# Rebalancing of DMA queues and load order, a new head order for the first output-projection columns, and a bridging matmul before the later column groups

A Trainium2 kernel in Tile, reviewed for correctness before it was run.

## The reference

~~~python
import jax, jax.numpy as jnp
from jax import lax
import numpy as np
D_MODEL = 2048
BATCH = 1
SEQ = 512
DEPTH = 1
D_MIX = D_MODEL
ROPE_THETA = 10000.0
RMS_EPS = 1e-6
NEG_INF = -1e30
TINY = 1e-30
Q_BLOCK = 128
WIDTH_A = D_MIX // 2
HEAD_DIM_A = 128
N_HEADS_A = WIDTH_A // HEAD_DIM_A
N_KV_A = 2
GROUP_A = N_HEADS_A // N_KV_A
KV_A = N_KV_A * HEAD_DIM_A
CMP_BLOCK = 32
CMP_STRIDE = 16
CMP_HIDDEN = 256
SEL_BLOCK = 64
SEL_TOPK = 16
SEL_Q_CHUNK = 32
WIN_A = 512
FORCE_SCORE = 1e4
WIDTH_B = D_MIX - WIDTH_A
HEAD_DIM_B = 64
N_HEADS_B = WIDTH_B // HEAD_DIM_B
N_KV_B = 2
GROUP_B = N_HEADS_B // N_KV_B
KV_B = N_KV_B * HEAD_DIM_B
WIN_B = 128
IN_SIZES = (WIDTH_A, KV_A, KV_A, KV_A, KV_A, KV_A, KV_A, WIDTH_A, 3 * N_HEADS_A,
            WIDTH_B, KV_B, KV_B, WIDTH_B)
D_IN = 2 * WIDTH_A + 6 * KV_A + 3 * N_HEADS_A + 2 * WIDTH_B + 2 * KV_B
kernel_name = 'nsa_swa_sink_hybrid_block'
def _rmsnorm(x, g):
    xf = x.astype(jnp.float32)
    y = xf * lax.rsqrt(jnp.mean(xf * xf, axis=-1, keepdims=True) + RMS_EPS)
    return (y * g.astype(jnp.float32)).astype(x.dtype)
def _heads(t, n, d):
    return t.reshape(t.shape[0], t.shape[1], n, d)
def _rope(x):
    S, d = x.shape[1], x.shape[-1]
    inv = ROPE_THETA ** (-jnp.arange(0, d, 2, dtype=jnp.float32) / d)
    ang = jnp.arange(S, dtype=jnp.float32)[:, None] * inv[None, :]
    cos = jnp.cos(ang)[None, :, None, :]
    sin = jnp.sin(ang)[None, :, None, :]
    xf = x.astype(jnp.float32)
    x1, x2 = xf[..., : d // 2], xf[..., d // 2:]
    return jnp.concatenate([x1 * cos - x2 * sin, x2 * cos + x1 * sin], axis=-1).astype(x.dtype)
def _masked_softmax(s, mask, sink=None):
    s = jnp.where(mask, s.astype(jnp.float32), NEG_INF)
    m = jnp.max(s, axis=-1, keepdims=True)
    if sink is not None:
        m = jnp.maximum(m, sink)
    e = jnp.where(mask, jnp.exp(s - m), 0.0)
    denom = jnp.sum(e, axis=-1, keepdims=True)
    if sink is not None:
        denom = denom + jnp.exp(sink - m)
    return e / jnp.maximum(denom, TINY)
def _compress(kv, pos_emb, w1, w2):
    B, S, Hkv, D = kv.shape
    n_c = (S - CMP_BLOCK) // CMP_STRIDE + 1
    idx = jnp.arange(n_c)[:, None] * CMP_STRIDE + jnp.arange(CMP_BLOCK)[None, :]
    blocks = kv[:, idx] + pos_emb[None, None, :, None, :].astype(kv.dtype)
    flat = blocks.transpose(0, 1, 3, 2, 4).reshape(B, n_c, Hkv, CMP_BLOCK * D)
    return jax.nn.silu(flat @ w1) @ w2
def _compressed_attention(q, kc, vc):
    S, D = q.shape[1], q.shape[-1]
    n_c = kc.shape[1]
    s = jnp.einsum('bskgd,bckd->bkgsc', q, kc) * (D ** -0.5)
    ends = jnp.arange(n_c) * CMP_STRIDE + CMP_BLOCK - 1
    mask = ends[None, :] <= jnp.arange(S)[:, None]
    p = _masked_softmax(s, mask)
    o = jnp.einsum('bkgsc,bckd->bskgd', p.astype(vc.dtype), vc)
    return o, p
def _select_blocks(p_cmp, S):
    n_c = p_cmp.shape[-1]
    n_sel = S // SEL_BLOCK
    c_start = np.arange(n_c) * CMP_STRIDE
    j_start = np.arange(n_sel) * SEL_BLOCK
    overlap = (c_start[:, None] < j_start[None, :] + SEL_BLOCK) & (c_start[:, None] + CMP_BLOCK > j_start[None, :])
    p_sel = jnp.einsum('bkgsc,cj->bksj', p_cmp, jnp.asarray(overlap, jnp.float32))
    t = jnp.arange(S)[:, None]
    j = jnp.arange(n_sel)[None, :]
    cur = t // SEL_BLOCK
    forced = (j == 0) | (j == cur) | (j == cur - 1)
    valid = j * SEL_BLOCK <= t
    score = jnp.where(forced, FORCE_SCORE, jnp.where(valid, p_sel, -1.0))
    _, idx = lax.top_k(score, min(SEL_TOPK, n_sel))
    return idx
def _selected_attention(q, k, v, idx):
    B, S, Hkv, G, D = q.shape
    K = idx.shape[-1]
    n_sel = S // SEL_BLOCK
    n_ch = S // SEL_Q_CHUNK
    kb = k.reshape(B, n_sel, SEL_BLOCK, Hkv, D).transpose(0, 3, 1, 2, 4)
    vb = v.reshape(B, n_sel, SEL_BLOCK, Hkv, D).transpose(0, 3, 1, 2, 4)
    gather = jax.vmap(jax.vmap(lambda blocks, i: blocks[i]))
    scale = D ** -0.5
    def chunk_fn(args):
        qc, ic, tc = args
        kg = gather(kb, ic)
        vg = gather(vb, ic)
        s = jnp.einsum('bckgd,bkcnld->bkgcnl', qc, kg) * scale
        tok = ic[..., None] * SEL_BLOCK + jnp.arange(SEL_BLOCK)
        mask = (tok <= tc[None, None, :, None, None])[:, :, None]
        C = qc.shape[1]
        p = _masked_softmax(s.reshape(B, Hkv, G, C, K * SEL_BLOCK), mask.reshape(B, Hkv, 1, C, K * SEL_BLOCK))
        p = p.reshape(B, Hkv, G, C, K, SEL_BLOCK)
        return jnp.einsum('bkgcnl,bkcnld->bckgd', p.astype(vg.dtype), vg)
    qs = jnp.moveaxis(q.reshape(B, n_ch, SEL_Q_CHUNK, Hkv, G, D), 1, 0)
    ids = jnp.moveaxis(idx.reshape(B, Hkv, n_ch, SEL_Q_CHUNK, K), 2, 0)
    ts = jnp.arange(S).reshape(n_ch, SEL_Q_CHUNK)
    o = lax.map(chunk_fn, (qs, ids, ts))
    return jnp.moveaxis(o, 0, 1).reshape(B, S, Hkv, G, D)
def _banded_attention(q, k, v, window, sink=None):
    B, S, Hkv, G, D = q.shape
    nq = S // Q_BLOCK
    kv_len = window + Q_BLOCK
    pad = ((0, 0), (window, 0), (0, 0), (0, 0))
    idx = jnp.arange(nq)[:, None] * Q_BLOCK + jnp.arange(kv_len)[None, :]
    kb = jnp.pad(k, pad)[:, idx]
    vb = jnp.pad(v, pad)[:, idx]
    qb = q.reshape(B, nq, Q_BLOCK, Hkv, G, D)
    s = jnp.einsum('bnqkgd,bnjkd->bnkgqj', qb, kb) * (D ** -0.5)
    key_pos = idx - window
    q_pos = jnp.arange(S).reshape(nq, Q_BLOCK)
    diff = q_pos[:, :, None] - key_pos[:, None, :]
    mask = ((diff >= 0) & (diff < window) & (key_pos[:, None, :] >= 0))[None, :, None, None]
    sink_b = None if sink is None else sink.astype(jnp.float32)[None, None, :, :, None, None]
    p = _masked_softmax(s, mask, sink_b)
    o = jnp.einsum('bnkgqj,bnjkd->bnqkgd', p.astype(vb.dtype), vb)
    return o.reshape(B, S, Hkv, G, D)
def setup_inputs(seed: int = 0) -> dict:
    key = jax.random.key(seed)
    ks = jax.random.split(key, 12)
    def nrm(k, shape, scale):
        return jax.random.normal(k, shape, jnp.float32) * scale
    flat_in = CMP_BLOCK * HEAD_DIM_A
    return {
        'x': nrm(ks[0], (BATCH, SEQ, D_MODEL), 1.0),
        'w_in': nrm(ks[1], (DEPTH, D_MODEL, D_IN), D_MODEL ** -0.5),
        'cmp_k_w1': nrm(ks[2], (DEPTH, flat_in, CMP_HIDDEN), flat_in ** -0.5),
        'cmp_k_w2': nrm(ks[3], (DEPTH, CMP_HIDDEN, HEAD_DIM_A), CMP_HIDDEN ** -0.5),
        'cmp_v_w1': nrm(ks[4], (DEPTH, flat_in, CMP_HIDDEN), flat_in ** -0.5),
        'cmp_v_w2': nrm(ks[5], (DEPTH, CMP_HIDDEN, HEAD_DIM_A), CMP_HIDDEN ** -0.5),
        'cmp_k_pos': nrm(ks[6], (DEPTH, CMP_BLOCK, HEAD_DIM_A), 0.1),
        'cmp_v_pos': nrm(ks[7], (DEPTH, CMP_BLOCK, HEAD_DIM_A), 0.1),
        'sinks': nrm(ks[8], (DEPTH, N_HEADS_B), 1.0),
        'w_out': nrm(ks[9], (DEPTH, D_MIX, D_MODEL), D_MIX ** -0.5),
        'norm_g': 1.0 + nrm(ks[10], (DEPTH, D_MODEL), 0.01),
        'final_g': 1.0 + nrm(ks[11], (D_MODEL,), 0.01),
    }
def reference(x, w_in, cmp_k_w1, cmp_k_w2, cmp_v_w1, cmp_v_w2, cmp_k_pos, cmp_v_pos, sinks, w_out, norm_g, final_g):
    B, S, _ = x.shape
    offsets = np.cumsum(IN_SIZES)[:-1].tolist()
    for l in range(DEPTH):
        h = _rmsnorm(x, norm_g[l])
        proj = h @ w_in[l]
        (qa, kca, vca, ksa, vsa, kwa, vwa, za, ga,
         qb, kb, vb, zb) = jnp.split(proj, offsets, axis=-1)
        qa = _rope(_heads(qa, N_HEADS_A, HEAD_DIM_A)).reshape(B, S, N_KV_A, GROUP_A, HEAD_DIM_A)
        kc = _compress(_rope(_heads(kca, N_KV_A, HEAD_DIM_A)), cmp_k_pos[l], cmp_k_w1[l], cmp_k_w2[l])
        vc = _compress(_heads(vca, N_KV_A, HEAD_DIM_A), cmp_v_pos[l], cmp_v_w1[l], cmp_v_w2[l])
        o_cmp, p_cmp = _compressed_attention(qa, kc, vc)
        sel_idx = _select_blocks(p_cmp, S)
        o_sel = _selected_attention(qa, _rope(_heads(ksa, N_KV_A, HEAD_DIM_A)), _heads(vsa, N_KV_A, HEAD_DIM_A), sel_idx)
        o_win = _banded_attention(qa, _rope(_heads(kwa, N_KV_A, HEAD_DIM_A)), _heads(vwa, N_KV_A, HEAD_DIM_A), WIN_A)
        gates = jax.nn.sigmoid(ga.astype(jnp.float32)).reshape(B, S, N_KV_A, GROUP_A, 3).astype(x.dtype)
        o_a = gates[..., 0:1] * o_cmp + gates[..., 1:2] * o_sel + gates[..., 2:3] * o_win
        y_a = o_a.reshape(B, S, WIDTH_A) * jax.nn.silu(za)
        qb = _rope(_heads(qb, N_HEADS_B, HEAD_DIM_B)).reshape(B, S, N_KV_B, GROUP_B, HEAD_DIM_B)
        o_b = _banded_attention(qb, _rope(_heads(kb, N_KV_B, HEAD_DIM_B)), _heads(vb, N_KV_B, HEAD_DIM_B),
                                WIN_B, sink=sinks[l].reshape(N_KV_B, GROUP_B))
        y_b = o_b.reshape(B, S, WIDTH_B) * jax.nn.silu(zb)
        x = x + jnp.concatenate([y_a, y_b], axis=-1) @ w_out[l]
    return _rmsnorm(x, final_g)
_drawn_inputs = setup_inputs
def setup_inputs(seed=0):
    import zlib
    import numpy as np
    out = dict(_drawn_inputs(seed))
    spreads = {}
    factors = {'cmp_k_w1': 2.782,
     'cmp_k_w2': 2.803,
     'cmp_k_pos': 8.0,
     'cmp_v_pos': 12.824,
     'sinks': 36.586,
     'norm_g': 8.0,
     'final_g': 33.758}
    for name, (base, spread) in spreads.items():
        noise = np.random.default_rng([zlib.crc32(name.encode()), seed]).standard_normal(out[name].shape)
        drawn = base * np.exp(spread * noise) if base else spread * noise
        out[name] = __import__('jax').numpy.asarray(drawn.astype(out[name].dtype))
    for name, factor in factors.items():
        out[name] = (out[name] * factor).astype(out[name].dtype)
    return out
~~~

## The kernel before

This version passed the check below.

Parts that the change does not touch are left out, as marked.

~~~python
from contextlib import ExitStack, contextmanager, nullcontext
import numpy as np
import concourse.bass as bass
import concourse.tile as tile
from concourse import mybir
from concourse.masks import make_identity
from concourse._compat import with_exitstack
F32 = mybir.dt.float32
F32R = mybir.dt.float32r
AF = mybir.ActivationFunctionType
ALU = mybir.AluOpType
AX = mybir.AxisListType
PSUM = bass.MemoryType.PSUM
P = 128
S = 512
D = 2048
KT = D // P
NQ = S // P
EPS = 1e-6
TINY = 1e-30
NEG = -1e30
SCALE_A = 128 ** -0.5
SCALE_B = 64 ** -0.5
CMP = 32
MOVING, EVEN, STILL = 0, 16, 32
WARM = 40
TAB_W = 512 + NQ * CMP + 256
@with_exitstack
def hybrid_block(ctx, tc, xT, xtm, w0, wv0, wv1, wz, wq, wo0, wos, cw1, cw2, cpos, e2, rope, tabs, sinks, gT, fg, out):
    nc = tc.nc
    pe, act, dve, pool = nc.tensor, nc.scalar, nc.vector, nc.gpsimd
    def sb(name, bufs=1, side=None):
        return tc.tile_pool(name=name, bufs=bufs, side=side)
    const = ctx.enter_context(sb("const"))
    wp = ctx.enter_context(sb("wp", bufs=3))
    ident = const.tile([P, P], F32, name="ident")
    make_identity(nc, ident)
    tab = const.tile([P, TAB_W], F32, name="tab")
    dmask = tab[:, 0:512]
    cmask = tab[:, 512:512 + NQ * CMP]
    bmask = tab[:, 512 + NQ * CMP:768 + NQ * CMP]
    small = const.tile([P, 8], F32, name="small")
    rstd, eps = small[:, 0:NQ], small[:, NQ:NQ + 1]
    rstdb = const.tile([P, S], F32, name="rstdb")
    gates = const.tile([P, NQ, 24], F32, name="gates")
    gt = const.tile([P, KT + 1], F32, name="gt")
    rowvalid = gt[:, KT:KT + 1]
    def dram(name, *shape):
        return tc.dram_tile(list(shape), F32, name=name)
    Kd = dram("Kd", 2, P, CMP + 1024)
    Vd = dram("Vd", 2, P, NQ - 1, 2, P)
    wd = dram("wd", 2, P, KT // 2, 256)
    yd = [dram(f"yd{h}", P, S) for h in range(16)]
    yw = [dram(f"yw{h}", 2, P, S) for h in range(8)]
    dve.memset(eps, EPS)
    act.activation(rstd[:, 0:1], eps, AF.Copy)
    last = {}
    raws = [0]
    def weights(tag):
        return (wk if tag == "raw3" else wp).tile([P, 1024], F32, name="raw", tag=tag, bufs=1)
    def raw():
        raws[0] += 1
        return weights(f"raw{raws[0] % 3}")
    def words(place):
        return [wp.tile([P, 1088], F32R, name=nm, tag=nm)[:, place:place + 1024] for nm in ("whi", "wlo")]
    def load_raw(src):
        rw = raw()
        last["dma"] = nc.sync.dma_start(rw, src).ins
        return rw
    def load_unit(src, width, opening=False, place=EVEN, after=None, after_lo=None, loaded=None):
        rw = loaded or raw()
        hi, lo = words(place)
        if loaded is None:
            last["dma"] = (nc.scalar if opening else nc.sync).dma_start(rw[:, :width], src).ins
        if opening:
            dve.tensor_copy(hi[:, :width], rw[:, :width])
        else:
            with tc.issue_after(after) if after else nullcontext():
                last["hi"] = act.activation(hi[:, :width], rw[:, :width], AF.Copy).ins
        with tc.issue_after(after_lo) if after_lo else nullcontext():
            last["lo"] = dve.tensor_tensor(out=lo[:, :width], in0=rw[:, :width], in1=hi[:, :width].bitcast(F32),
                                           op=ALU.subtract).ins
        return hi, lo
    edge = ctx.enter_context(sb("edge", side="right"))
    edge.tile([P, 8], F32, name="edge")
# ... lines 86 to 88 left out
    xh = xpool.tile([P, KT, S], F32R, name="xh")
    xl = xpool.tile([P, KT, S], F32R, name="xl")
    angles = xstack.enter_context(sb("angles", side="right"))
    cosA = angles.tile([P, S], F32, name="cosA")
    sinA = angles.tile([P, S], F32, name="sinA")
    cosB, sinB = cosA, sinA
    qf = xstack.enter_context(sb("qf", side="right"))
    recent = {}
    def mm3(ps, ah, al, bh, bl, first, last, go_on=False):
        pe.matmul(ps, ah, bh, start=first, stop=False, skip_group_check=go_on)
        pe.matmul(ps, ah, bl, start=False, stop=False, skip_group_check=go_on)
        recent["mm"] = pe.matmul(ps, al, bh, start=False, stop=last, skip_group_check=go_on).ins
    def rope_mul(t1, t2, ps, cos, sin):
        dve.tensor_tensor(out=t1, in0=ps, in1=cos, op=ALU.mult)
        dve.tensor_tensor(out=t2[0:64], in0=ps[64:128], in1=sin[64:128], op=ALU.mult)
# ... lines 104 to 108 left out
    psp = ctx.enter_context(tc.tile_pool(name="psp", bufs=2, space=PSUM, side="right"))
    ps0 = p0.enter_context(tc.tile_pool(name="ps0", bufs=1, space=PSUM))
    def tmp(name):
        return s0b.tile([P, S], F32, name=name, tag="tmp", bufs=5)
# ... lines 113 to 119 left out
    def split_x(k, xr):
# ... lines 121 to 125 left out
        else:
            sq = s0b.tile([P, S], F32, name="sq", tag="sq", bufs=1)
# ... lines 128 to 130 left out
    def bank(i):
        if i >= 6:
            return psp.tile([P, 512], F32, name="pj", tag="pj")
        return ps0.tile([P, 512], F32, name=f"bank{i}", tag=f"bank{i}")
    sqa = s0.tile([P, S], F32, name="sqa", tag="sqa")
    ones = s0.tile([P, P], F32, name="ones")
    dve.memset(ones, 1.0)
    still = s0.tile([P, P], mybir.dt.bfloat16, name="still")
# ... lines 139 to 172 left out
    pu = [yp.tile([P, 4, 256], F32R, name=f"pu{j}", tag=f"yp{j}") for j in range(8)]
    qw = [qf.tile([P, 8, 256], F32R, name=f"qw{e}") for e in range(2)]
# ... lines 175 to 182 left out
    def proj(src, parity=None, jobs=None, place=None):
        ps = place() if place else psp.tile([P, S], F32, name="pj", tag="pj")
# ... lines 185 to 198 left out
    def z_evac(ps):
        zr = wk.tile([P, S], F32, name="zr", tag="t2", bufs=1)
        st = wk.tile([P, S], F32, name="st", tag="st")
# ... lines 202 to 205 left out
    def q_rope(ps, cos, sin, t1=None):
        if t1 is None:
            t1 = wk.tile([P, S], F32, name="t1", tag="t1", bufs=1)
        t2 = wk.tile([P, S], F32, name="t2", tag="t2", bufs=1)
        rope_mul(t1, t2, ps, cos, sin)
        pool.tensor_tensor(out=t1, in0=t1, in1=t2, op=ALU.add)
        return t1
    def q_evac(ps, cos, sin):
        return q_split(q_rope(ps, cos, sin))
    def q_split(t1, engine=pool):
        qh = wk.tile([P, S], F32R, name="qh", tag="qh", bufs=1)
        ql = wk.tile([P, S], F32R, name="ql", tag="ql", bufs=1)
        last["qh"] = act.activation(qh, t1, AF.Copy).ins
        engine.tensor_tensor(out=ql, in0=t1, in1=qh.bitcast(F32), op=ALU.subtract)
        return qh, ql
    def y_pair(j):
        pair = yp.tile([P, 2, S], F32, name=f"yp{j}", tag=f"yp{j}")
        yt[2 * j], yt[2 * j + 1] = pair[:, 0, :], pair[:, 1, :]
    def finish(h, op, st):
        dst = yt[h] if yt[h] is not None else st
        dve.scalar_tensor_tensor(out=dst, in0=op, scalar=0.5, in1=st, op0=ALU.mult, op1=ALU.mult)
        if yt[h] is None:
            nc.sync.dma_start(yd[h], st)
    psB = ExitStack()
    pst = psB.enter_context(tc.tile_pool(name="pstB", bufs=2, space=PSUM, side="left"))
    psob = psB.enter_context(tc.tile_pool(name="psob", bufs=1, space=PSUM, side="left"))
    psb = ExitStack()
    pssb = psb.enter_context(tc.tile_pool(name="pssB", bufs=2, space=PSUM, side="right"))
    wks = ctx.enter_context(ExitStack())
    wk = wks.enter_context(sb("wk", bufs=2))
    wk.tile([P, 32], F32, name="space", tag="space", bufs=1)
# ... lines 237 to 239 left out
    def split_pt(tp):
        ph, pl = [wk.tile([P, S], F32R, name=nm, tag=nm)[:, 0:tp.shape[-1]] for nm in ("ph", "pl")]
        act.activation(ph, tp, AF.Copy)
        dve.tensor_tensor(out=pl, in0=tp, in1=ph.bitcast(F32), op=ALU.subtract)
        return ph, pl
    vbf = wb.tile([P, NQ, P], F32, name="vbf")
    sk = wb.tile([P, 5, 16], F32, name="sk")
    nc.sync.dma_start(sk[:, 0, :], sinks)
    act.activation(sk[:, 1, :], sk[:, 0, :], AF.Copy, scale=-1.0)
    KBH = wb.tile([P, 2, S], F32R, name="KBH")
    KBL = wb.tile([P, 2, S], F32R, name="KBL")
    VB = wb.tile([P, NQ, 2, P], F32R, name="VB")
    def build_k(t1, g):
        kd = wb.tile([P, S], F32, name="kd", tag="kd")
# ... lines 254 to 264 left out
    def qb_evac(ps, i):
        t1 = q_rope(ps, cosB, sinB)
        if i % 2:
            both = wk.tile([P, 2, S], F32R, name="qs", tag="raw3", bufs=1)
            where = [both[:, v, :] for v in range(2)]
        else:
            where = [wk.tile([P, S], F32R, name="qs", tag=f"q{w}", bufs=1) for w in "hl"]
# ... lines 272 to 281 left out
    def softmax_b(i, q2):
# ... lines 283 to 286 left out
        for part in range(2):
            sums = wk.tile([P, 3, 2, 2], F32, name="sums", tag="sums")
            mn, dn, ex = sums[:, 0], sums[:, 1], sums[:, 2]
            for e in range(2):
                qt = 2 * part + e
                tt = wb.tile([P, 2, 256], F32, name="ttb", tag="ttb", bufs=6)
# ... lines 293 to 295 left out
                sp = pssb.tile([P, 2, 256], F32, name="spb", tag="spb")
# ... lines 297 to 320 left out
    def attn_b(i, tts, st):
        g = i // 4
        op = psob.tile([P, NQ, 2, P], F32, name="opb", tag="opb")
        for kt in (0, 2, 3, 1):
            tp = pst.tile([P, S], F32, name="tp", tag="tp")
            nsl = 2 if kt < 3 else 1
            n = nsl * 256
            for s in range(nsl):
                c0 = 0 if (s == 1 or kt == 0) else P
                for v in range(2):
                    o = (2 * s + v) * P
                    pe.transpose(tp[:, o:o + P], tts[kt + s][:, v, c0:c0 + P], ident)
            ph, pl = [p.rearrange("p (q v c) -> p q v c", v=2, c=P) for p in split_pt(tp[:, 0:n])]
            for a in ((0, 1) if kt == 1 else (0,)):
                at = slice(a, a + (1 if kt == 1 else nsl))
                ot = slice(kt + at.start, kt + at.stop)
                pe.matmul(op[:, ot], VB[:, kt, g, :], ph[:, at], start=kt in (0, 2), stop=False)
                pe.matmul(op[:, ot], VB[:, kt, g, :], pl[:, at], start=False, stop=kt == 1)
        ob = wb.tile([P, S], F32, name="ob", tag="ob")
        oc = ob.rearrange("p (q c) -> p q c", c=P)
        for v in range(2):
            hs = slice(v * 64, v * 64 + 64)
            act.activation(oc[hs], op[64:128, :, v, :], AF.Copy)
            dve.tensor_tensor(out=oc[hs], in0=op[0:64, :, v, :], in1=oc[hs], op=ALU.add)
        finish(i, ob, st)
        store_words(i, st, ob.bitcast(F32R))
    def store_words(h, y, hi):
        act.activation(hi, y, AF.Copy)
        nc.sync.dma_start(yw[h][0], hi.bitcast(F32))
        less = wk.tile([P, S], F32R, name="less", tag="xr", bufs=1)
        act.activation(less, hi.bitcast(F32), AF.Copy, scale=-1.0)
        nc.sync.dma_start(yw[h][1], y)
        pool.dma_start(yw[h][1], less.bitcast(F32), accum_op=ALU.add)
    def rows(m):
        if m < 6:
            xr = rb.tile([P, 2, S], F32, name="rows", tag="rows")
        else:
            xr = wk.tile([P, 2, S], F32, name="rows", tag="raw3", bufs=1)
        with tc.issue_after(last["dma"]):
            nc.sync.dma_start(xr, xT[:, 2 * m:2 * m + 2, :])
        return xr
    def build(m, xr):
        two = wb.tile([P, 2, 256], F32, name="wf", tag="kd") if m < 6 else \
            wk.tile([P, 2, 256], F32, name="wf", tag="t1", bufs=1)
        words = [xf[nm, m] for nm in "puq"] + [[two[:, e].bitcast(F32R) for e in range(2)]]
        ge, go = [gt[:, 2 * m + e:2 * m + e + 1] for e in range(2)]
        a11, a21, a12, a22 = xr[:, 0, H0], xr[:, 0, H1], xr[:, 1, H0], xr[:, 1, H1]
        with tc.issue_after(last["lo"]), tc.issue_after(last["hi"]):
            act.activation(xr[:, 1, :], xr[:, 1, :], AF.Copy, scale=go)
# ... lines 370 to 373 left out
            for (hi, lo), src, scale in zip(words, (a11, a12, a21, a22), (1.0, -1.0, ge, 1.0)):
                act.activation(hi, src, AF.Copy, scale=scale)
                dve.scalar_tensor_tensor(out=lo, in0=src, scalar=scale, in1=hi.bitcast(F32), op0=ALU.mult,
                                         op1=ALU.subtract)
        with tc.issue_after(last["dma"]):
            nc.sync.dma_start(wd.rearrange("e p m c -> p e m c")[:, :, m], two)
    def tok_chunk(wsrc, ks, width, accs, u, shared, pair=None):
        hi, lo = pair or load_unit(wsrc[:, u], ks * width, place=MOVING)
        for j in range(ks):
            k = ks * u + j
            for t in range(NQ):
                ts = slice(t * P, (t + 1) * P)
                mm3(accs[t][:, 0:width], xh[:, k, ts], xl[:, k, ts], hi[:, j * width:(j + 1) * width],
                    lo[:, j * width:(j + 1) * width], k == 0 and not (shared and t % 2),
                    k == KT - 1 and (t % 2 == 1 or not shared))
    q1, z1 = proj(wz[1]), proj(wz[9])
    kb1 = wk.tile([P, S], F32, name="kb1", tag="xr", bufs=1)
    q_rope(acc0[0], cosB, sinB, kb1)
    q2 = qb_evac(acc0[2], 0)
    build_k(kb1, 0)
    vt = wk.tile([P, S], F32, name="vt", tag="t1", bufs=1)
    dve.tensor_tensor(out=vt, in0=acc0[1], in1=rstdb, op=ALU.mult)
    tp = pst.tile([P, S], F32, name="tp", tag="tp")
    for t in range(NQ):
        pe.transpose(tp[:, t * P:t * P + P], vt[:, t * P:t * P + P], ident)
    act.activation(vbf.rearrange("p a b -> p (a b)"), tp, AF.Copy)
    build_v()
    sts = [z_evac(acc0[3])]
    qn = qb_evac(q1, 1)
    sts.append(z_evac(z1))
    xr = None
    for i in range(8):
# ... lines 406 to 412 left out
        if i + 2 < 8:
            spare = (lambda: psob.tile([P, 2, S], F32, name="opb", tag="opb")[:, 0]) if i == 0 else None
            qn = qb_evac(proj(wz[i + 2], place=spare), i + 2)
        if i == 6:
            nc.sync.dma_start(cosA, rope[:, 0, :])
# ... lines 418 to 434 left out
    VH, VL = [kv.tile([P, NQ - 1, 2, P], F32R, name=f"V{e}") for e in "HL"]
    VF = kv.tile([P, 2, 2, 256], F32, name="VF")
    VC = [kv.tile([P, P], F32R, name=f"VC{g}") for g in range(2)]
    ahead = ExitStack()
    quarters = [ahead.enter_context(sb(f"ahead{e}", side="right")).tile([P, 1024], F32, name=f"ahead{e}") for e in range(2)]
    KH = KL = None
    pps = ExitStack()
    pp = pps.enter_context(sb("pp"))
    def v_evac(w, accs):
        other = [wk.tile([P, NQ, P], F32R, name="v1", tag=tag, bufs=1 + (w == 0)) for tag in (("ph", "pl"), ("xr", "t2"))[w]]
        vts = []
        for t in range(NQ):
            vt = VF[:, t // 2, w, :] if t % 2 else wk.tile([P, 256], F32, name="vt", tag=(("qh", "ql"), ("t1", "pcr"))[w][t // 2], bufs=1)
            act.activation(vt, accs[t][:, 0:256], AF.Copy, scale=rstd[:, t:t + 1])
            vts.append(vt)
        for t, vt in enumerate(vts[:NQ - 1]):
            for g, (h, l) in enumerate(((VH[:, t, w], VL[:, t, w]), (other[0][:, t], other[1][:, t]))):
                vg = vt[:, g * P:g * P + P]
                act.activation(h, vg, AF.Copy)
                pool.tensor_tensor(out=l, in0=vg, in1=h.bitcast(F32), op=ALU.subtract)
        for e in range(2):
            pool.dma_start(Vd[e, :, :, w], other[e][:, 0:NQ - 1].bitcast(F32))
    ps1s = ExitStack()
    ps1 = [ps1s.enter_context(tc.tile_pool(name=f"ps1{side[0]}", bufs=1, space=PSUM, side=side)) for side in ("left", "right")]
    def bank(i):
        return ps1[i // 4].tile([P, S], F32, name=f"bank{i}", tag=f"bank{i}")
    cw2s = pp.tile([P, 2, 2, P], F32, name="cw2s")
    nc.sync.dma_start(cw2s, cw2)
    E2 = pp.tile([P, 64], F32, name="E2")
    nc.sync.dma_start(E2, e2)
    pos = pp.tile([P, 2, 32], F32, name="pos")
    nc.sync.dma_start(pos, cpos)
    posw = pp.tile([P, 2, 32, 2], F32R, name="posw")
    act.activation(posw[:, :, :, 0], pos, AF.Copy)
    dve.tensor_tensor(out=posw[:, :, :, 1], in0=pos, in1=posw[:, :, :, 0].bitcast(F32), op=ALU.subtract)
    kvts = [pp.tile([P, 2, 16, 33], F32, name=f"kvt{b}", tag=f"kvt{b}") for b in range(2)]
    for b in range(2):
        dve.memset(kvts[b][:, :, :, 32:33], 0.0)
    def split(hi, lo, src):
        act.activation(hi, src, AF.Copy)
        last["lo"] = dve.tensor_tensor(out=lo, in0=src, in1=hi.bitcast(F32), op=ALU.subtract).ins
    def unit(raw):
        hi, lo = words(STILL)
# ... lines 478 to 494 left out
    def seven(i, early=(), done=None, hooks=None, extra=None, final=False, apart=False):
# ... lines 496 to 504 left out
        pa, pb = [psp.tile([P, S], F32, name="pj", tag="pj") for e in range(2)][::1 - 2 * (len(turns) % 2)]
        turns.append(i)
        if apart:
            qv, zr = [wk.tile([P, S], F32, name=nm, tag="st") for nm in ("t1", "zr")]
        else:
            qv = wk.tile([P, S], F32, name="t1", tag="t1", bufs=1)
            zr = wk.tile([P, S], F32, name="zr", tag="xr", bufs=1)
# ... lines 512 to 576 left out
    def turn(v, out=None, engine=None):
        t2 = wk.tile([P, S], F32, name="t2", tag="t2", bufs=1)
# ... lines 579 to 587 left out
    def pair(h, hooks=None, extra=None):
# ... lines 589 to 593 left out
        def silu():
            st = wk.tile([P, S], F32, name="st", tag="st")
# ... lines 596 to 599 left out
    def compress_unit(b, u, acc, pair=None):
        F = wk.tile([P, 4, P], F32R, name="F", tag=("ph", "pl")[u % 2])
# ... lines 602 to 611 left out
        for half in range(2):
            n = half if u % 2 else 2
            r = wk.tile([P, S], F32, name="cw", tag="st") if n == 2 else \
                wk.tile([P, S], F32, name="cw", tag=("qh", "ql")[n], bufs=1)
# ... lines 616 to 622 left out
    def compress_sum(acc):
        a1 = wk.tile([P, 256], F32, name="a1", tag="pd", bufs=1)
        act.activation(a1, acc[:, 0:256], AF.Copy)
        return a1
    def compress_hidden(a1, hp):
        for i in range(2):
            pe.matmul(hp[:, i * 64:i * 64 + 64], a1[:, i * P:(i + 1) * P], E2, start=True, stop=True)
        th = pp.tile([P, P], F32, name="th0", tag="th0")
        act.activation(th, hp[:, 0:P], AF.Tanh, scale=0.5)
        sl = pp.tile([P, 2, 64], F32, name="sl", tag="sl")
# ... lines 633 to 635 left out
    def compressed_keys(acc):
# ... lines 637 to 640 left out
        kct = pp.tile([P, 64], F32, name="kct")
        act.activation(kct, kcp[:, 0:64], AF.Copy, scale=0.5)
        k0, k1 = [pp.tile([P, 2, CMP], F32R, name=f"k{g}w") for g in range(2)]
# ... lines 644 to 650 left out
    def compressed_values(sl):
        for g in range(2):
            sr = wk.tile([P, 2, 4, 32], F32, name="sr", tag="pcr", bufs=1)
# ... lines 654 to 659 left out
            vc = wk.tile([P, P], F32, name="vc", tag="pd", bufs=1)
# ... lines 661 to 665 left out
    def key_words(v, g, w):
        if not g:
            views = [k[:, CMP:].rearrange("p (t w c) -> p w t c", w=2, c=P)[:, w] for k in (KH, KL)]
        else:
            tiles = [wk.tile([P, S], F32R, name="k1", tag="ph"), wk.tile([P, S], F32R, name="k1", tag="pl")]
# ... lines 671 to 678 left out
    def fifth(n):
        return pp.tile([P, 1056], F32, name="raw5", tag=f"kvt{n}")[:, 0:1024]
    def sums(t, src, first, other):
        last["dma"] = nc.sync.dma_start(t, src[first]).ins
        pool.dma_start(t, src[other], accum_op=ALU.add)
    def fifth_sum(g):
# ... lines 685 to 688 left out
        return t
    def keys(g, hooks, early=()):
        def one(v):
            turn(v)
# ... lines 693 to 698 left out
    def values(v, g):
        dve.tensor_tensor(out=kvts[1][:, g, :, 0:32], in0=by_block(v), in1=by_block(rstdb), op=ALU.mult)
    def units(b, us):
        return [lambda u=u: compress_unit(b, u, cacc[b]) for u in us]
    def turned(ps, out, tags):
        t1, t2 = rope_mul(*[wk.tile([P, S], F32, name="t", tag=tag, bufs=1) for tag in tags], ps, cosA, sinA)
        dve.tensor_tensor(out=out, in0=by_block(t1), in1=by_block(t2), op=ALU.add)
    banks6 = [bank(e) for e in range(6)]
    vacc = [banks6[0:4], [banks6[4 + t // 2][:, t % 2 * 256:t % 2 * 256 + 256] for t in range(NQ)]]
    first_words = load_unit(wv1[:, 0], 1024, place=MOVING)
    for g in range(2):
        turned(kc[g], kvts[0][:, g, :, 0:32], (("t1", "t2"), ("qh", "ql"))[g])
    for g in range(2):
        values(proj(wz[18 + g]), g)
    cacc = [psp.tile([P, S], F32, name="pj", tag="pj"), None]
    xr = rows(6)
    early, ready = quarters[:1], quarters[1:]
    with tc.issue_after(last["dma"]):
        nc.sync.dma_start(*early, wq[0][3])
        sums(*ready, wq[0], 0, 2)
    places = [words(MOVING), words(EVEN), words(EVEN)]
    def by_halves(src):
        rw = raw()
        last["dma"] = nc.sync.dma_start(rw, src).ins
        for cs in (slice(0, 512), slice(512, 1024)):
            split(places[0][0][:, cs], places[0][1][:, cs], rw[:, cs])
        return places[0]
    for u in range(4):
        tok_chunk(wv1, 4, 256, vacc[1], u, True, by_halves(wv1[:, u]) if u else first_words)
        for n in (2 * u, 2 * u + 1):
            compress_unit(0, n, cacc[0], places[1 + n % 2])
        if u == 0:
            build(6, xr)
            xr = rows(7)
        if u == 2:
            build(7, xr)
    for u in range(8):
        tok_chunk(wv0, 2, 280, vacc[0], u, False)
        if u == 0:
            v_evac(1, vacc[1])
            csum = compress_sum(cacc[0])
            cacc[1] = bank(4)
        compress_unit(1, u, cacc[1])
        if u == 1:
            k0w = compressed_keys(csum)
        if u == 3:
            with tc.issue_after(last["dma"]):
                early.append(load_quarter(wq[0], tags[0], 0))
    def gate_evac():
        for t in range(NQ):
            dve.tensor_scalar(gates[:, t, :], vacc[0][t][:, 256:280], rstd[:, t:t + 1], None, op0=ALU.mult)
        act.activation(gates, gates, AF.Tanh, scale=0.5)
        dve.tensor_scalar(gates, gates, 0.5, 0.5, op0=ALU.mult, op1=ALU.add)
        gc = gates[:, 0, :].rearrange("p (h b) -> p h b", b=3)[:, :, 0]
        dve.tensor_scalar(gc, gc, rowvalid, None, op0=ALU.mult)
    early += [load_quarter(wq[0], c, quarter) for c, quarter in zip(tags[2:], (2, 1))]
    with tc.issue_after(last["lo"]):
        for ms in (slice(0, 4), slice(4, 8)):
# ... lines 757 to 767 left out
    KH, KL = [kv.tile([P, CMP + 1056], F32R, name=f"K{e}")[:, 0:CMP + 1024] for e in "HL"]
# ... lines 769 to 779 left out
    pst = psl.enter_context(tc.tile_pool(name="pst", bufs=2, space=PSUM, side="left"))
    pso = psl.enter_context(tc.tile_pool(name="pso", bufs=1, space=PSUM, side="left"))
    sA = ExitStack()
    pss = sA.enter_context(tc.tile_pool(name="pssA", bufs=1, space=PSUM, side="right"))
    wa = sA.enter_context(sb("wa"))
    wa.tile([P, 16], F32, name="space")
    def attn_a(h, qh, ql, st):
        g = h // 4
        op = pso.tile([P, S], F32, name="op", tag="op")
        tc_ = wa.tile([P, NQ, CMP], F32, name="tc_", tag="tc_")
        pc = wa.tile([P, NQ, 4, CMP], F32, name="pc", tag="pc")
        for pair in range(2):
            tt = wa.tile([P, 1792 if pair else 768], F32, name=f"tt{pair}", tag=f"tt{pair}")
            sums = wk.tile([P, 2, 2, 3], F32, name="sums", tag="sums")
# ... lines 794 to 796 left out
            for i in range(2):
                qt = 2 * pair + i
                n = (qt + 1) * P
                sp = pss.tile([P, 1536], F32, name="sp", tag="sp")
# ... lines 801 to 840 left out
            for bi in range(0, len(blocks), 2):
                tp = pst.tile([P, S], F32, name="tp", tag="tp")
# ... lines 843 to 855 left out
            tp = pst.tile([P, S], F32, name="tp", tag="tp")
# ... lines 857 to 861 left out
            pd = wk.tile([P, 256], F32, name="pd", tag="pd", bufs=1)
            pcr = wk.tile([P, 256], F32R, name="pcr", tag="pcr", bufs=1)
# ... lines 864 to 870 left out
    def y_back(j):
        y_pair(j)
        for h in (2 * j, 2 * j + 1):
            if h < 15:
                nc.sync.dma_start(yt[h], yd[h])
    yh, yl = [[w[:, (2 * f + 1) % 17, :] for f in range(16)] for w in (xh, xl)]
    def words_back(fs):
        for f in fs:
            for e in range(2):
                last["dma"] = nc.sync.dma_start((yh, yl)[e][f].bitcast(F32), yw[f][e]).ins
    for h in range(8):
        qq, st = pair(h) if h else head0
        if h == 7:
            def behind(f, *a):
                with tc.issue_after(last["dma"]):
                    return f(*a)
            first_units = [load_raw(wo0[:, 0, 0])]
            behind(words_back, range(4))
            first_units.append(behind(load_raw, wo0[:, 0, 1]))
            for j in range(4, 8):
                y_back(j)
            behind(words_back, range(4, 8))
            first_units.append(behind(load_raw, wo0[:, 0, 2]))
            for j in range(4):
                behind(y_back, j)
        attn_a(h, *qq, st)
        if h == 3:
            for e in range(2):
# ... lines 899 to 904 left out
    psf1 = ctx.enter_context(tc.tile_pool(name="psf1", bufs=2, space=PSUM, side="right"))
# ... lines 906 to 909 left out
    xs0 = [so.tile([P, 2, 512], F32, name=f"xs0{T}") for T in range(2)]
    ssq = so.tile([P, NQ, 6], F32, name="ssq")
    dve.memset(ssq[:, :, 0:1], EPS)
    rs2 = so.tile([P, NQ, 2], F32, name="rs2")
# ... lines 914 to 922 left out
    cmb.tile([P, 48], F32, name="space")
    def p_words(place):
        return [cmb.tile([P, 2112], F32R, name=f"p{e}", tag=f"p{e}")[:, place:place + 2048] for e in "hl"]
    pq = [p.rearrange("p (m c) -> p m c", c=256) for p in p_words(16)]
    cmb.tile([P, 16], F32, name="space2")
    def combos(m):
# ... lines 929 to 935 left out
        for nm, src in (("p", a11), ("u", a12), ("q", a21)):
            if nm == "p":
                hi, lo = pq[0][:, m], pq[1][:, m]
            else:
                hi = cmb.tile([P, 256], F32R, name=f"{nm}h{m}")
                lo = cmb.tile([P, 256], F32R, name=f"{nm}l{m}")
# ... lines 942 to 956 left out
    def square(dst, src):
        w = src.shape[-1]
        sq = so.tile([P, S], F32, name="sq", tag="sq")
# ... lines 960 to 975 left out
    def scale_dve(t, n):
        v, r = xs[n][t // 2][:, t % 2, :], rs2[:, t, 1:2]
        if n == 3:
            dve.scalar_tensor_tensor(out=v, in0=v, scalar=r, in1=fgt[1][:, 512:1024], op0=ALU.mult, op1=ALU.mult)
        else:
            dve.tensor_scalar(v, v, r, None, op0=ALU.mult)
        write(t, n)
    def inverse(t):
        dve.reciprocal(rs2[:, t, 1:2], rs2[:, t, 1:2])
    for first, act_behind, dve_behind in ((8, last["exp", 1], last["gate", 0]), (12, last["exp", 3], last["gate", 1])):
        with tc.issue_after(act_behind), tc.issue_after(dve_behind):
            for f in range(first, first + 4):
                split_y(f)
    psl.close()
    psf2 = ctx.enter_context(tc.tile_pool(name="psf2", bufs=4, space=PSUM, side="left"))
    def banks(n):
        if n % 2 == 0:
            return [psf1.tile([P, S], F32, name="oa", tag="oa") for t in range(2)] + \
                   [psp.tile([P, S], F32, name="pj", tag="pj") for t in range(2)]
        return [psf2.tile([P, S], F32, name="oa", tag="oa") for t in range(4)]
    def quarter_banks(from_pool, tag):
        two = [from_pool.tile([P, S], F32, name=tag, tag=tag) for e in range(2)]
        return [two[t // 2][:, t % 2 * 256:t % 2 * 256 + 256] for t in range(NQ)]
    acc = [quarter_banks(psp, "pj"), quarter_banks(psf1, "oa")]
    for c, u, ms in ((0, 0, ()), (0, 1, ()), (0, 2, ()), (1, 0, (0, 1, 2)), (1, 1, (3, 4)), (1, 2, (5, 6)), (0, 3, ()),
                     (1, 3, (7,))):
        hi, lo = load_unit(wo0[:, c, u], 1024, place=MOVING, loaded=first_units.pop(0) if first_units else None, after=last["qh"],
                           after_lo=low_y[11] if (c, u) == (0, 2) else last["turn"])
        words_of = last["lo"]
        with tc.issue_after(recent["mm"]) if (c, u) == (1, 3) else nullcontext():
            for j in range(4):
                f = 4 * u + j
                ws = slice(j * 256, j * 256 + 256)
                for t in range(NQ):
                    ts = slice(t * P, (t + 1) * P)
                    mm3(acc[c][t], yh[f][:, ts], yl[f][:, ts], hi[:, ws], lo[:, ws], f == 0 and t % 2 == 0,
                        f == 15 and t % 2 == 1)
        with tc.issue_after(words_of), tc.issue_after(last["gate", 1]):
            for m in ms:
                combos(m)
    for T in range(2):
        with tc.issue_after(last["dma"]):
            nc.sync.dma_start(xs0[T], xtm[:, 2 * T:2 * T + 2, 0:512])
    def first_rows():
# ... lines 1020 to 1026 left out
    def other_words():
        behind = last["lo"]
        with tc.issue_after(low_y[15]):
            for m in range(8):
                split_to(*ops["q", m], sources[m][1])
            for m in range(8):
                split_to(*ops["w", m], yt[2 * m + 1][:, H1])
        last["lo"] = behind
    def u_words():
        behind = last["lo"]
        with tc.issue_after(low_y[15]):
            for m in range(8):
                split_to(*ops["u", m], sources[m][0])
        last["lo"] = behind
    def late(k):
        return yp.tile([P, 2, S], F32, name=f"late{k}", tag=f"yp{k}")
    def halves(raw, to=None):
        hi, lo = to or words(MOVING)
        split_to(hi, lo, raw)
        return hi, lo
    def as_pair(b):
        return b.rearrange("p (t c) -> p t c", c=256)
    fgt = []
    for n in range(1, 4):
        xs.append([late(2 * n - 2 + T) for T in range(2)])
        src = wos[n - 1]
        ba, bb, bx, bc = [as_pair(b) for b in banks(n)]
        xa = [x[:, :, H0] for x in xs[n]]
        xb = [x[:, :, H1] for x in xs[n]]
        def scratch():
            return so.tile([P, 2, 256], F32, name="e", tag="e", bufs=3)
        def load(dst, quarter, g):
            last["dma"] = nc.sync.dma_start(dst, src[quarter, g]).ins
            return dst
        def load_rows():
            for T in range(2):
                with tc.issue_after(last["dma"]):
                    nc.sync.dma_start(xs[n][T], xtm[:, 2 * T:2 * T + 2, n * 512:n * 512 + 512])
        def load_gain():
            for k in range(2):
                ft = late(6 + k).rearrange("p a b -> p (a b)")
                with tc.issue_after(last["dma"]):
                    nc.sync.dma_start(ft, fg[:, k * 1024:k * 1024 + 1024])
                fgt.append(ft)
        def rw():
            return wr.tile([P, 1024], F32, name="rw", tag="rw", bufs=2)
        def chain():
            return wr.tile([P, 1024], F32, name="ch", tag="ch", bufs=2)
# ... lines 1075 to 1081 left out
        def add_to(cs, others):
            with tc.issue_after(last["lo"]):
                for c, o in zip(cs, others):
                    dve.tensor_tensor(out=c, in0=c, in1=o, op=ALU.add)
        def product(bank, units, op, new, ts=(0, 1)):
            for m in range(8):
                hi, lo = units[m // 4]
# ... lines 1089 to 1094 left out
        def plus(out, a, b, op=ALU.add):
            dve.tensor_tensor(out=out, in0=a, in1=b, op=op)
        u3 = [halves(load(raw(), 0, g)) for g in range(2)]
        e3 = scratch()
        if n < 3:
            product(ba, u3, "p", True)
            act.activation(e3, ba, AF.Copy)
        r22 = [load(rw(), 3, g) for g in range(2)]
        if n > 1:
            load_rows()
        if n < 3:
            product(bb, [halves(r) for r in r22], "22", True)
        if n == 1:
            first_rows()
# ... lines 1109 to 1155 left out
        else:
            r12 = [load(raw(), 1, g) for g in range(2)]
            bat = [ba, as_pair(psf1.tile([P, S], F32, name="oa", tag="oa"))]
            bxt = [bx, as_pair(psf1.tile([P, S], F32, name="oa", tag="oa"))]
            bct = [bc, as_pair(psp.tile([P, S], F32, name="pj", tag="pj"))]
            b2 = as_pair(psp.tile([P, S], F32, name="pj", tag="pj"))
# ... lines 1162 to 1174 left out
            def row_sum(t, dst, src, row):
                plus(dst, dst, src)
                square(ssq[:, t, 4:5], row)
            def mm(*a):
                with tc.issue_after(recent["mm"]):
                    product(*a)
# ... lines 1181 to 1278 left out
def kernel(**inputs):
# ... lines 1280 to 1291 left out
    zb = [cols(4888 + i * P, P) for i in range(8)]
    first = np.concatenate([cols(4632, P)[:, :, perm], cols(4760, P), qb[0], zb[0]], axis=2)
    pairs = [(1664, 2176), (1536, 2048)] + [(h * P, 2560 + h * P) for h in range(8)]
    e2 = np.tile(np.eye(64, dtype=np.float32), (2, 1))
    for r in range(0, P, 32):
        g = r // 32 % 2
        e2[r + 31, g * 32:g * 32 + 32] = 1.0
    ro, tabs = _tables()
    arrays = {
        "xT": x.reshape(S, KT, P).transpose(2, 1, 0),
        "xtm": x.reshape(NQ, P, D).transpose(1, 0, 2),
        "w0": first.reshape(P, 8, 1024),
        "wv0": np.concatenate([cols(1792, 256), cols(3584, 24)], axis=2).reshape(P, 8, 560),
        "wv1": cols(2304, 256).reshape(P, 4, 1024),
        "wz": np.stack(qb + zb + [cols(1024 + i * P, P) for i in range(4)]).reshape(20, P, 2, 1024),
        "wq": np.stack([np.stack([cols(o, P)[:, e::2] for e in range(2) for o in pair]) for pair in pairs])
        .reshape(10, 4, P, 1024),
        "wo0": wo[:, :, 0].reshape(4, 4, P, 2, 256).transpose(2, 3, 0, 1, 4).reshape(P, 2, 4, 1024),
        "wos": wo[:, :, 1:].reshape(2, 4, 2, P, 3, 2, 256).transpose(4, 2, 5, 0, 3, 1, 6).reshape(3, 4, 2, P, 1024),
        "cw1": np.stack([a["cmp_k_w1"][0], a["cmp_v_w1"][0]]).reshape(2, 32, P, 256).transpose(2, 0, 1, 3)
        .reshape(P, 2, 8, 1024),
        "cw2": np.stack([a["cmp_k_w2"][0], a["cmp_v_w2"][0]]).reshape(2, 2, P, P).transpose(2, 0, 1, 3),
        "cpos": np.stack([a["cmp_k_pos"][0], a["cmp_v_pos"][0]]).transpose(2, 0, 1),
        "e2": e2,
        "rope": ro,
        "tabs": tabs,
        "sinks": np.broadcast_to(a["sinks"][0][None, :], (P, 16)),
        "gT": np.concatenate([a["norm_g"][0].reshape(KT, P).T, (np.arange(P)[:, None] >= 31).astype(np.float32)], axis=1),
        "fg": np.broadcast_to(a["final_g"][None, :], (P, D)),
    }
    arrays = {k: np.ascontiguousarray(v) for k, v in arrays.items()}
    nc = _bacc.Bacc("TRN2", target_bir_lowering=False, num_devices=1, dynamic_dma_scratch_size=1024)
    args = [nc.dram_tensor(k, v.shape, _mybir.dt.from_np(v.dtype), kind="ExternalInput").ap() for k, v in arrays.items()]
    out = nc.dram_tensor("out_0", (P, NQ, D), F32, kind="ExternalOutput").ap()
# ... lines 1326 to 1331 left out
~~~

## The change

The change takes pressure off the sync DMA queue. Stores of the first eight heads move to the GpSimd queue, several weight loads are issued later, and only six heads keep their high and low words in DRAM, so heads 6 and 7 are split on chip from the reloaded `yt`. The first output projection then walks heads through `ORDER`, with `wo0` permuted on the host to match, so that heads still being split come later. One extra matmul into a bank of the next group keeps TensorE occupied between the two phases, and the early value transposes get their own staging tiles so they need not wait for the query path.

~~~diff
--- before.py
+++ after.py
@@ -23,8 +23,9 @@
 SCALE_B = 64 ** -0.5
 CMP = 32
 MOVING, EVEN, STILL = 0, 16, 32
 WARM = 40
+ORDER = [0, 1, 2, 3, 4, 5, 8, 9, 10, 11, 6, 7, 12, 13, 14, 15]
 TAB_W = 512 + NQ * CMP + 256
 @with_exitstack
 def hybrid_block(ctx, tc, xT, xtm, w0, wv0, wv1, wz, wq, wo0, wos, cw1, cw2, cpos, e2, rope, tabs, sinks, gT, fg, out):
     nc = tc.nc
@@ -50,9 +51,9 @@
     Kd = dram("Kd", 2, P, CMP + 1024)
     Vd = dram("Vd", 2, P, NQ - 1, 2, P)
     wd = dram("wd", 2, P, KT // 2, 256)
     yd = [dram(f"yd{h}", P, S) for h in range(16)]
-    yw = [dram(f"yw{h}", 2, P, S) for h in range(8)]
+    yw = [dram(f"yw{h}", 2, P, S) for h in range(6)]
     dve.memset(eps, EPS)
     act.activation(rstd[:, 0:1], eps, AF.Copy)
     last = {}
     raws = [0]
@@ -62,11 +63,11 @@
         raws[0] += 1
         return weights(f"raw{raws[0] % 3}")
     def words(place):
         return [wp.tile([P, 1088], F32R, name=nm, tag=nm)[:, place:place + 1024] for nm in ("whi", "wlo")]
-    def load_raw(src):
+    def load_raw(src, width=1024):
         rw = raw()
-        last["dma"] = nc.sync.dma_start(rw, src).ins
+        last["dma"] = nc.sync.dma_start(rw[:, :width], src).ins
         return rw
     def load_unit(src, width, opening=False, place=EVEN, after=None, after_lo=None, loaded=None):
         rw = loaded or raw()
         hi, lo = words(place)
@@ -224,9 +225,9 @@
     def finish(h, op, st):
         dst = yt[h] if yt[h] is not None else st
         dve.scalar_tensor_tensor(out=dst, in0=op, scalar=0.5, in1=st, op0=ALU.mult, op1=ALU.mult)
         if yt[h] is None:
-            nc.sync.dma_start(yd[h], st)
+            (pool if h < 8 else nc.sync).dma_start(yd[h], st)
     psB = ExitStack()
     pst = psB.enter_context(tc.tile_pool(name="pstB", bufs=2, space=PSUM, side="left"))
     psob = psB.enter_context(tc.tile_pool(name="psob", bufs=1, space=PSUM, side="left"))
     psb = ExitStack()
@@ -342,15 +343,16 @@
             hs = slice(v * 64, v * 64 + 64)
             act.activation(oc[hs], op[64:128, :, v, :], AF.Copy)
             dve.tensor_tensor(out=oc[hs], in0=op[0:64, :, v, :], in1=oc[hs], op=ALU.add)
         finish(i, ob, st)
-        store_words(i, st, ob.bitcast(F32R))
+        if i < 6:
+            store_words(i, st, ob.bitcast(F32R))
     def store_words(h, y, hi):
         act.activation(hi, y, AF.Copy)
-        nc.sync.dma_start(yw[h][0], hi.bitcast(F32))
+        pool.dma_start(yw[h][0], hi.bitcast(F32))
         less = wk.tile([P, S], F32R, name="less", tag="xr", bufs=1)
         act.activation(less, hi.bitcast(F32), AF.Copy, scale=-1.0)
-        nc.sync.dma_start(yw[h][1], y)
+        pool.dma_start(yw[h][1], y)
         pool.dma_start(yw[h][1], less.bitcast(F32), accum_op=ALU.add)
     def rows(m):
         if m < 6:
             xr = rb.tile([P, 2, S], F32, name="rows", tag="rows")
@@ -388,15 +390,16 @@
                     k == KT - 1 and (t % 2 == 1 or not shared))
     q1, z1 = proj(wz[1]), proj(wz[9])
     kb1 = wk.tile([P, S], F32, name="kb1", tag="xr", bufs=1)
     q_rope(acc0[0], cosB, sinB, kb1)
+    vts = [wk.tile([P, 256], F32, name="vt", tag=tag, bufs=1) for tag in ("pd", "pcr")]
+    for vt, hs in zip(vts, (H0, H1)):
+        dve.tensor_tensor(out=vt, in0=acc0[1][:, hs], in1=rstdb[:, hs], op=ALU.mult)
     q2 = qb_evac(acc0[2], 0)
     build_k(kb1, 0)
-    vt = wk.tile([P, S], F32, name="vt", tag="t1", bufs=1)
-    dve.tensor_tensor(out=vt, in0=acc0[1], in1=rstdb, op=ALU.mult)
     tp = pst.tile([P, S], F32, name="tp", tag="tp")
     for t in range(NQ):
-        pe.transpose(tp[:, t * P:t * P + P], vt[:, t * P:t * P + P], ident)
+        pe.transpose(tp[:, t * P:t * P + P], vts[t // 2][:, t % 2 * P:t % 2 * P + P], ident)
     act.activation(vbf.rearrange("p a b -> p (a b)"), tp, AF.Copy)
     build_v()
     sts = [z_evac(acc0[3])]
     qn = qb_evac(q1, 1)
@@ -458,11 +461,9 @@
     ps1 = [ps1s.enter_context(tc.tile_pool(name=f"ps1{side[0]}", bufs=1, space=PSUM, side=side)) for side in ("left", "right")]
     def bank(i):
         return ps1[i // 4].tile([P, S], F32, name=f"bank{i}", tag=f"bank{i}")
     cw2s = pp.tile([P, 2, 2, P], F32, name="cw2s")
-    nc.sync.dma_start(cw2s, cw2)
     E2 = pp.tile([P, 64], F32, name="E2")
-    nc.sync.dma_start(E2, e2)
     pos = pp.tile([P, 2, 32], F32, name="pos")
     nc.sync.dma_start(pos, cpos)
     posw = pp.tile([P, 2, 32, 2], F32R, name="posw")
     act.activation(posw[:, :, :, 0], pos, AF.Copy)
@@ -712,11 +713,8 @@
         values(proj(wz[18 + g]), g)
     cacc = [psp.tile([P, S], F32, name="pj", tag="pj"), None]
     xr = rows(6)
     early, ready = quarters[:1], quarters[1:]
-    with tc.issue_after(last["dma"]):
-        nc.sync.dma_start(*early, wq[0][3])
-        sums(*ready, wq[0], 0, 2)
     places = [words(MOVING), words(EVEN), words(EVEN)]
     def by_halves(src):
         rw = raw()
         last["dma"] = nc.sync.dma_start(rw, src).ins
@@ -724,19 +722,30 @@
             split(places[0][0][:, cs], places[0][1][:, cs], rw[:, cs])
         return places[0]
     for u in range(4):
         tok_chunk(wv1, 4, 256, vacc[1], u, True, by_halves(wv1[:, u]) if u else first_words)
+        if u == 3:
+            first_raw = load_raw(wv0[:, 0], 560)
         for n in (2 * u, 2 * u + 1):
             compress_unit(0, n, cacc[0], places[1 + n % 2])
+        with tc.issue_after(last["dma"]):
+            if u == 1:
+                last["dma"] = nc.sync.dma_start(*early, wq[0][3]).ins
+            if u == 2:
+                sums(*ready, wq[0], 0, 2)
+            if u == 3:
+                nc.sync.dma_start(cw2s, cw2)
+                last["dma"] = nc.sync.dma_start(E2, e2).ins
         if u == 0:
             build(6, xr)
             xr = rows(7)
         if u == 2:
             build(7, xr)
     for u in range(8):
-        tok_chunk(wv0, 2, 280, vacc[0], u, False)
+        tok_chunk(wv0, 2, 280, vacc[0], u, False, None if u else load_unit(None, 560, place=MOVING, loaded=first_raw))
         if u == 0:
-            v_evac(1, vacc[1])
+            with tc.issue_after(last["hi"]):
+                v_evac(1, vacc[1])
             csum = compress_sum(cacc[0])
             cacc[1] = bank(4)
         compress_unit(1, u, cacc[1])
         if u == 1:
@@ -888,9 +897,9 @@
             behind(words_back, range(4))
             first_units.append(behind(load_raw, wo0[:, 0, 1]))
             for j in range(4, 8):
                 y_back(j)
-            behind(words_back, range(4, 8))
+            behind(words_back, range(4, 6))
             first_units.append(behind(load_raw, wo0[:, 0, 2]))
             for j in range(4):
                 behind(y_back, j)
         attn_a(h, *qq, st)
@@ -981,11 +990,12 @@
             dve.tensor_scalar(v, v, r, None, op0=ALU.mult)
         write(t, n)
     def inverse(t):
         dve.reciprocal(rs2[:, t, 1:2], rs2[:, t, 1:2])
-    for first, act_behind, dve_behind in ((8, last["exp", 1], last["gate", 0]), (12, last["exp", 3], last["gate", 1])):
+    for fs, act_behind, dve_behind in ((ORDER[6:12], last["exp", 1], last["gate", 0]),
+                                       (ORDER[12:], last["exp", 3], last["gate", 1])):
         with tc.issue_after(act_behind), tc.issue_after(dve_behind):
-            for f in range(first, first + 4):
+            for f in fs:
                 split_y(f)
     psl.close()
     psf2 = ctx.enter_context(tc.tile_pool(name="psf2", bufs=4, space=PSUM, side="left"))
     def banks(n):
@@ -1003,17 +1013,21 @@
                            after_lo=low_y[11] if (c, u) == (0, 2) else last["turn"])
         words_of = last["lo"]
         with tc.issue_after(recent["mm"]) if (c, u) == (1, 3) else nullcontext():
             for j in range(4):
-                f = 4 * u + j
+                f = ORDER[4 * u + j]
                 ws = slice(j * 256, j * 256 + 256)
                 for t in range(NQ):
                     ts = slice(t * P, (t + 1) * P)
                     mm3(acc[c][t], yh[f][:, ts], yl[f][:, ts], hi[:, ws], lo[:, ws], f == 0 and t % 2 == 0,
                         f == 15 and t % 2 == 1)
         with tc.issue_after(words_of), tc.issue_after(last["gate", 1]):
             for m in ms:
                 combos(m)
+    banks1 = banks(1)
+    flat = xh.rearrange("p k s -> p (k s)")
+    with tc.issue_after(recent["mm"]):
+        recent["mm"] = pe.matmul(banks1[3], yh[0][:, 0:P], flat[:, 2 * S + 32:3 * S + 32], start=True, stop=True).ins
     for T in range(2):
         with tc.issue_after(last["dma"]):
             nc.sync.dma_start(xs0[T], xtm[:, 2 * T:2 * T + 2, 0:512])
     def first_rows():
@@ -1049,9 +1063,9 @@
     fgt = []
     for n in range(1, 4):
         xs.append([late(2 * n - 2 + T) for T in range(2)])
         src = wos[n - 1]
-        ba, bb, bx, bc = [as_pair(b) for b in banks(n)]
+        ba, bb, bx, bc = [as_pair(b) for b in (banks1 if n == 1 else banks(n))]
         xa = [x[:, :, H0] for x in xs[n]]
         xb = [x[:, :, H1] for x in xs[n]]
         def scratch():
             return so.tile([P, 2, 256], F32, name="e", tag="e", bufs=3)
@@ -1096,9 +1110,10 @@
             dve.tensor_tensor(out=out, in0=a, in1=b, op=op)
         u3 = [halves(load(raw(), 0, g)) for g in range(2)]
         e3 = scratch()
         if n < 3:
-            product(ba, u3, "p", True)
+            with tc.issue_after(recent["mm"]) if n == 1 else nullcontext():
+                product(ba, u3, "p", True)
             act.activation(e3, ba, AF.Copy)
         r22 = [load(rw(), 3, g) for g in range(2)]
         if n > 1:
             load_rows()
@@ -1305,9 +1320,9 @@
         "wv1": cols(2304, 256).reshape(P, 4, 1024),
         "wz": np.stack(qb + zb + [cols(1024 + i * P, P) for i in range(4)]).reshape(20, P, 2, 1024),
         "wq": np.stack([np.stack([cols(o, P)[:, e::2] for e in range(2) for o in pair]) for pair in pairs])
         .reshape(10, 4, P, 1024),
-        "wo0": wo[:, :, 0].reshape(4, 4, P, 2, 256).transpose(2, 3, 0, 1, 4).reshape(P, 2, 4, 1024),
+        "wo0": wo[ORDER][:, :, 0].reshape(4, 4, P, 2, 256).transpose(2, 3, 0, 1, 4).reshape(P, 2, 4, 1024),
         "wos": wo[:, :, 1:].reshape(2, 4, 2, P, 3, 2, 256).transpose(4, 2, 5, 0, 3, 1, 6).reshape(3, 4, 2, P, 1024),
         "cw1": np.stack([a["cmp_k_w1"][0], a["cmp_v_w1"][0]]).reshape(2, 32, P, 256).transpose(2, 0, 1, 3)
         .reshape(P, 2, 8, 1024),
         "cw2": np.stack([a["cmp_k_w2"][0], a["cmp_v_w2"][0]]).reshape(2, 2, P, P).transpose(2, 0, 1, 3),
~~~

## The check

The check is the build for the chip, then a run in the instruction-level simulator with its race detector on. The run must end, and the outputs must be finite and agree with the reference within bounds. The ways it can end:

A. it passes
B. a data race: two accesses to the same memory (SBUF, PSUM or DRAM) that nothing orders, a PSUM bank conflict among them
C. a semaphore race: a wait that different increments can meet, or an increment or clear that is not ordered with a wait and can change what the wait sees
D. deadlock or hang: instructions wait on each other for ever, whether the build finds the cycle, the simulator stops, or the run times out
E. NaN or inf turns up in an output or on the way
F. wrong values: finite, but they differ from the reference by more than the check allows
G. a read of memory that was never written or still holds another tile's data, or an access out of bounds
H. the build refuses the kernel: no space, an operand or instruction that the hardware rules do not allow, or a check of the builder such as low-precision accumulation
I. the chip stops the program with an error

## The review, before the run

**Head order.** `ORDER` is a permutation of 0..15 that starts with 0 and ends with 15. The flags `f == 0 and t % 2 == 0` and `f == 15 and t % 2 == 1` therefore still fall on the first and last products of each bank. On the host, `wo[ORDER][:, :, 0].reshape(4, 4, P, 2, 256)` puts head `ORDER[4u+j]` at unit u, row j. The kernel reads `f = ORDER[4 * u + j]`, so the two agree. `wos` stays in natural order, as do `sources` and `combos`.

**Heads 6 and 7.** `yw` has six entries, and `words_back(range(4))` plus `range(4, 6)` stay inside it. `ORDER[6:12]` is 8, 9, 10, 11, 6, 7 and `ORDER[12:]` is 12..15. Every f from 0 to 15 is thus filled exactly once, by DMA or by `split_y`. Their slots in `xh` are 13 and 15, distinct from all others under `(2f+1) % 17`. `yt[6]` and `yt[7]` come from `yd` through `y_back(3)`, traced before `split_y`. `combos`, which may change its sources in place, is traced afterwards. `low_y[11]` and `low_y[15]` still exist.

**Pool stores (least trust).** `pool.dma_start(yw[h][1], y)` is now followed by a pool DMA with `accum_op=ALU.add` on the same DRAM bytes. The Trainium skill, "DMA: Bandwidth & Descriptors", says that sharing a queue does not order two DMAs and that an accumulate must wait for the earlier completion. Both go to a tracked `dram_tile`, so the write-after-write dependency produces a semaphore wait. The earlier form needed the same dependency across two queues. The `st` and `ob` slots are held until their readers finish. The dtype is F32 on both sides, and the shape is the one the accumulate already used.

**Bridging matmul.** It reads `flat[:, 2*S+32:3*S+32]`, which is 480 columns of slot 2 (`yh[9]`) and 32 of slot 3 (`yh[1]`). Both are written and already consumed by the products before it. The output is 512 fp32 columns, one bank, with `start=True, stop=True`, so no group stays open. `banks1[3]` becomes `bc`. Its first real product must already carry a start, because that physical bank held attention data earlier; this clears the bits left by the extra write. `psf2` has four buffers for four tiles, and `banks(1)` is not called again. The issue edges (last projection product, bridge, `ba` product) follow trace order and make no cycle.

**Early `wv0` load.** `first_raw` replaces one `raw()` call by another, so the three-tag rotation keeps its total. It writes 560 columns and `load_unit(None, 560, ...)` reads 560. Its slot was last held by the `wv1` unit at u = 1, already split. `v_evac(1)` behind `last["hi"]` is safe: that activation needs `first_raw` and a `whi` slot freed by earlier products, neither of which depends on `v_evac`. The bank 4 reuse still waits on the evacuation reads.

**Moved loads.** `cw2s` and `E2` are loaded at u = 3 of the `wv1` loop. Their first visible use is `compressed_keys` at u = 1 of the `wv0` loop. `*early` has one element at u = 1; the append comes later. `ready` is filled at u = 2, before `keys(1, ...)` consumes it.

**Value staging.** Two `[P, 256]` tiles in `pd` and `pcr` match the size these `wk` tags have elsewhere. Transposes index `vts[t // 2]` at `t % 2 * P`, which covers all four token blocks. `H0` and `H1` must be bound above this point; the omitted setup lines near `pu` and `qw` are the natural place, and this is not visible.

**Numerics.** The high and low split of heads 6 and 7 is the one used for heads 8 to 15. Only the summation order changes.

Chances: A 0.85, B 0.04, C 0.01, D 0.03, E 0.01, F 0.02, G 0.02, H 0.02, I 0.00.

Forecast: A

## The result

The version passed the check. It also gave the right result on a Trainium2 chip.

## Which parts matter

Each of these was run through the same check:

- the change without its part at lines 66 to 352 (from `def load_raw(src):`) of the kernel before: was refused by the build ("IndexError: list index out of range /   line 1341, in kernel: hybrid_block(tc, *args, out) /   line 428, in hybrid_block: attn_b(i, tts, sts[i])")
- the change without its part at lines 392 to 718 (from `q2 = qb_evac(acc0[2], 0)`) of the kernel before: passed the check
- the change without its part at lines 728 to 892 (from `for n in (2 * u, 2 * u + 1):`) of the kernel before: was refused by the build ("IndexError: list index out of range /   line 1331, in kernel: hybrid_block(tc, *args, out) /   line 890, in hybrid_block: behind(words_back, range(4, 8))")

## Why

**Six `yw` entries.** `yw` is built with `range(6)`, so three places must agree: the guard `if i < 6:` before `store_words`, `words_back` over `range(4)` and `range(4, 6)`, and heads 6 and 7 in `ORDER[6:12]`. Two runs bear on this. Without the part that holds the guard, the build stopped at `attn_b(i, tts, sts[i])` with an `IndexError`. Without the part with the shorter read range, it stopped at `behind(words_back, range(4, 8))` with the same error. Both refusals fit the seventh entry being indexed.

**Heads 6 and 7.** `finish` stores them to `yd`, `y_back(3)` reloads them into `yt`, and `split_y` writes their words before any product reads them. The slots `(2f+1) % 17` are 13 and 15, which no other head uses. Left out of the `split_y` lists, they would have multiplied whatever `xh` and `xl` still held there.

**Head order.** `wo[ORDER]` permutes the weight rows and `f = ORDER[4 * u + j]` permutes the heads. With only one of the two, heads 6 to 11 would have met the wrong weights and given finite wrong values. `ORDER` starts with 0 and ends with 15, so `f == 0` still opens each bank and `f == 15` still closes it. Neither half was run left out.

**Stores on the GpSimd queue.** A plain store to `yw[h][1]` is followed by `pool.dma_start(yw[h][1], less.bitcast(F32), accum_op=ALU.add)`. The Trainium skill, "DMA: Bandwidth & Descriptors", says a shared queue does not order them and the accumulate must wait for the first completion. `yw` is a `tc.dram_tile`, so that wait comes from the tracked write-after-write dependency, and the later sync reads are tracked too. With a shared queue in place of the wait, the add could have read old bytes.

**Bridging matmul.** It reads 480 columns of slot 2 (head 9) and 32 of slot 3 (head 1). The projection has read both by then, so they are written. It fills one whole bank with `start=True, stop=True` and shares it with no open group. `issue_after(recent["mm"])` puts it behind the last projection product, and the `ba` product behind it. The result stays harmless only if the first real product into `bc` also starts its group. That line is left out above, but a stray 512-column product added to `bc` would be expected to show in the output, and the output was right.

**The early `wv0` load.** `first_raw` is held from `load_raw(wv0[:, 0], 560)` until `load_unit(None, 560, place=MOVING, loaded=first_raw)` splits it. The raw tags turn over three, with one buffer each. Between the two stand two `compress_unit` calls. If each takes one raw tile, neither returns to that tag. A third call there would have: its load stands before the split in code order, so it would wait for a tile that only the later split frees, and later work could close that into a deadlock. `v_evac` is placed behind `last["hi"]`, an activation earlier in the code. What that activation waits for, the `first_raw` load and a `whi` slot freed by earlier products, is earlier still, so no cycle arises.

**Moved loads and value tiles.** The `E2` load at u = 3 still comes before `compressed_keys` at u = 1 of the next loop. Leaving out the part from `q2 = qb_evac(acc0[2], 0)` onward restores the earlier loads while the new ones stay, and it passed. Doing `sums` twice is harmless because it begins with a plain overwrite. So that part is not needed to pass the check.

**Not settled.** No run leaves out `ORDER` or the bridging matmul alone. How many raw tiles `compress_unit` takes is not shown. No timing is shown.

## On a chip

On the chip, that the accumulate into `yw[h][1]` always finds the earlier store landed rests on the tracked wait, because the skill page on DMA says a shared queue gives no such order. This version also gave the right result on a Trainium2 chip, which supports it but does not cover every timing.

## The review in hindsight

The forecast was right. The deciding steps were tying `wo[ORDER]` to `f = ORDER[4 * u + j]`, checking that every head is filled once by `words_back` or `split_y`, and noting that the DRAM tile, not the GpSimd queue, orders the store and the accumulate. The refusal at `words_back` fits the agreement it checked between `yw` and `words_back`; the refusal at `attn_b` concerns the guard `if i < 6:`, which the review did not name.

One step is weaker than it reads: "`first_raw` replaces one `raw()` call by another, so the three-tag rotation keeps its total." The total is not what matters. What matters is how many `raw()` calls fall between the early load and the split that frees its tile, with three tags of one buffer each. Two `compress_unit` calls stand there, and the review did not count them.

The next claim, "Its slot was last held by the `wv1` unit at u = 1", holds only if those units take no raw tile. If each takes one, the count from u = 1 (chunk, two units, chunk, two units, chunk, then `first_raw`) gives the unit with n = 4 as the last holder. Either holder has been read earlier in code order, so the conclusion stands.

## What to carry to other kernels

When an array of saved tiles is made shorter, change its writers, its readers and the code that takes over the dropped entries together; here two runs that kept only some of these were refused by the build. When a load is moved earlier in a rotation of single-buffer tags, count the other tiles taken before the loaded one is freed, not the total over the loop. When two DMAs to the same bytes move onto one queue, look for the completion wait between them, because the queue does not order them.
